# A change to a kernel

A Trainium2 kernel in Tile. Each change is traced through the code before it is run; then its result is given, and at the end why.

## The inputs

From the reference program:

~~~python
D_MODEL = 1024
BATCH = 1
SEQ = 512
DEPTH = 1
HEAD_DIM = 64
DIFF_HEADS = 4
DIFF_QK = 2 * HEAD_DIM
DIFF_V = 2 * HEAD_DIM
DIFF_WIDTH = DIFF_HEADS * DIFF_V
SWA_Q_HEADS = 8
SWA_KV_HEADS = 2
SWA_GROUP = SWA_Q_HEADS // SWA_KV_HEADS
SWA_WIDTH = SWA_Q_HEADS * HEAD_DIM
WINDOW = 128
BLOCK = 128
MIX_WIDTH = DIFF_WIDTH + SWA_WIDTH
N_ATT_HEADS = SWA_Q_HEADS + DIFF_HEADS
COL_DQ = DIFF_HEADS * DIFF_QK
COL_DK = DIFF_HEADS * DIFF_QK
COL_DV = DIFF_HEADS * DIFF_V
COL_SQ = SWA_Q_HEADS * HEAD_DIM
COL_SK = SWA_KV_HEADS * HEAD_DIM
COL_SV = SWA_KV_HEADS * HEAD_DIM
IN_WIDTH = COL_DQ + COL_DK + COL_DV + COL_SQ + COL_SK + COL_SV
SPLITS = (COL_DQ, COL_DQ + COL_DK, COL_DQ + COL_DK + COL_DV, COL_DQ + COL_DK + COL_DV + COL_SQ, COL_DQ + COL_DK + COL_DV + COL_SQ + COL_SK)
PEER_HEADS = 8
N_KEYS = 128
N_EXPERTS = N_KEYS * N_KEYS
PEER_QUERY = 256
PEER_HALF = PEER_QUERY // 2
PEER_TOPK = 16
PEER_CHUNK = 128
LN_EPS = 1e-5
DEEPNORM_ALPHA = (2 * DEPTH) ** 0.25
def setup_inputs(seed: int = 0) -> dict:
    key = jax.random.key(seed)
    ks = jax.random.split(key, 20)
    f32 = jnp.float32
    def nrm(k, shape, s):
        return jax.random.normal(k, shape, f32) * s
    col = jnp.arange(IN_WIDTH)
    is_v = ((col >= SPLITS[1]) & (col < SPLITS[2])) | (col >= SPLITS[4])
    col_scale = jnp.where(is_v, DEEPNORM_BETA, 1.0).astype(f32)
    L, D = DEPTH, D_MODEL
    return {
        "x": nrm(ks[0], (BATCH, SEQ, D), 1.0),
        "c": nrm(ks[1], (BATCH, D), 1.0),
        "w_ada": nrm(ks[2], (L, D, 6 * D), D ** -0.5),
        "b_ada": nrm(ks[3], (L, 6 * D), 0.01),
        "w_in": nrm(ks[4], (L, D, IN_WIDTH), D ** -0.5) * col_scale,
        "lambda_q1": nrm(ks[5], (L, HEAD_DIM), 0.1),
        "lambda_k1": nrm(ks[6], (L, HEAD_DIM), 0.1),
        "lambda_q2": nrm(ks[7], (L, HEAD_DIM), 0.1),
        "lambda_k2": nrm(ks[8], (L, HEAD_DIM), 0.1),
        "subln_g": 1.0 + nrm(ks[9], (L, DIFF_V), 0.02),
        "sinks": nrm(ks[10], (L, SWA_Q_HEADS), 0.5),
        "w_out": nrm(ks[11], (L, MIX_WIDTH, D), MIX_WIDTH ** -0.5 * DEEPNORM_BETA),
        "ln1_g": 1.0 + nrm(ks[12], (L, D), 0.02),
        "ln1_b": nrm(ks[13], (L, D), 0.02),
        "w_pq": nrm(ks[14], (L, D, PEER_HEADS * PEER_QUERY), D ** -0.5),
        "sub_keys": nrm(ks[15], (L, PEER_HEADS, 2, N_KEYS, PEER_HALF), PEER_HALF ** -0.5),
        "u_tab": nrm(ks[16], (L, N_EXPERTS, D), D ** -0.5 * DEEPNORM_BETA),
        "v_tab": nrm(ks[17], (L, N_EXPERTS, D), DEEPNORM_BETA),
        "ln2_g": 1.0 + nrm(ks[18], (L, D), 0.02),
        "ln2_b": nrm(ks[19], (L, D), 0.02),
    }
def setup_inputs(seed=0):
    import zlib
    import numpy as np
    out = dict(_drawn_inputs(seed))
    spreads = {}
    factors = {'b_ada': 4.283,
     'lambda_q1': 8.0,
     'lambda_k1': 3.389,
     'lambda_q2': 4.881,
     'lambda_k2': 6.329,
     'subln_g': 7.271,
     'sinks': 5.878,
     'ln2_g': 2.909,
     'ln2_b': 2.842}
    for name, (base, spread) in spreads.items():
        noise = np.random.default_rng([zlib.crc32(name.encode()), seed]).standard_normal(out[name].shape)
        drawn = base * np.exp(spread * noise) if base else spread * noise
        out[name] = __import__('jax').numpy.asarray(drawn.astype(out[name].dtype))
    for name, factor in factors.items():
        out[name] = (out[name] * factor).astype(out[name].dtype)
    return out
~~~

## The kernel

This version passes the check below. Parts that the changes do not touch are left out, as marked.

~~~python
import math
from contextlib import ExitStack
import numpy as np
import concourse.bass as bass
import concourse.tile as tile
from concourse import mybir
from concourse.masks import make_identity
from concourse._compat import with_exitstack
F32 = mybir.dt.float32
F32R = mybir.dt.float32r
BF = mybir.dt.bfloat16
I32 = mybir.dt.int32
U32 = mybir.dt.uint32
AF = mybir.ActivationFunctionType
OP = mybir.AluOpType
AX = mybir.AxisListType
P = 128
D = 1024
S = 512
NT = S // P
KB = D // P
H = 8
K16 = 16
NKEY = 128
DT = NT - 1
TD = DT * P
TG = 16
NTG = TD // TG
EPS = 1e-5
ALPHA = 2.0 ** 0.25
LAM0 = 0.8 - 0.6 * math.exp(-0.0)
LOWEST = -3.0e38
NB = 32
GB = 8
NS = 80
GRATE = 0.54
HU = 64
T0U = P + HU
TU = S - T0U
LAST = 6
GBUF = 5
RA = 1.6
RB = 1.9
RV = 1.45
@with_exitstack
def layer(ctx: ExitStack, tc: tile.TileContext, A, out, dbg=None):
    nc = tc.nc
    dma = nc.sync.dma_start
    dbg = dbg or {}
    const = ctx.enter_context(tc.tile_pool(name="const", bufs=1))
    stream = ctx.enter_context(tc.tile_pool(name="stream", bufs=1))
    hpool = ctx.enter_context(tc.tile_pool(name="hpool", bufs=1))
    dram = ctx.enter_context(tc.tile_pool(name="dram", bufs=1, space=bass.MemoryType.DRAM))
    ident = const.tile([P, P], F32, name="ident")
    make_identity(nc, ident)
    iota = const.tile([P, P], F32, name="iota")
    mhalf = const.tile([P, 1], F32, name="mhalf")
    nc.vector.memset(mhalf, -0.5)
    modc = const.tile([P, 48], F32, name="modc")
    bada = const.tile([P, 48], F32, name="bada")
    x1_d = [dram.tile([P, D], F32, name=f"x1_d{t}") for t in range(NT)]
    h2_d = [dram.tile([P, D], F32, name=f"h2_d{t}") for t in range(2)]
    g2_d = dram.tile([1, D], F32, name="g2_d")
    a_d = [dram.tile([P, TU], F32, name=f"a_d{e}") for e in range(NS)]
    g_d = dram.tile([NTG, P, NKEY, TG], F32, name="g_d")
    pace = [None]
    def paced(ins):
        if pace[0] is not None:
            tc.add_manual_dep(ins.ins, pace[0].ins.name,
                              mybir.DependencyInfo(mybir.DependencyClass.NoSync, mybir.DependencyReason.DATA),
                              reason="spread over the blocks")
    def split(src, shape, eng_hi=None):
        hi = stream.tile(shape, F32R, name="hi", tag="hi", bufs=3)
        lo = stream.tile(shape, F32R, name="lo", tag="lo", bufs=3)
        nc.scalar.copy(hi, src)
        split.last = nc.vector.tensor_sub(lo, src, hi.bitcast(F32))
        return hi, lo
    def load_raw(src, shape):
        raw = stream.tile(shape, F32, name="raw", tag="raw", bufs=3)
        dma(raw, src)
        return raw
    def mm3(ps, lh, ll, rh, rl, first, last):
        nc.tensor.matmul(ps, lh, rh, start=first, stop=False)
        nc.tensor.matmul(ps, lh, rl, start=False, stop=False)
        nc.tensor.matmul(ps, ll, rh, start=False, stop=last)
    def rsqrt_eps(pool, src, n, scale=1.0):
        v = pool.tile([P, n], F32, name="rs_v", tag="rs_v", bufs=4)
        nc.vector.tensor_scalar(v, src, scale, EPS, op0=OP.mult, op1=OP.add)
        r = pool.tile([P, n], F32, name="rs_r", tag="rs_r", bufs=4)
        nc.gpsimd.tensor_tensor(r, v, mhalf.to_broadcast([P, n]), op=OP.pow)
        return r
    def normalize(pool, pre, half):
        st = pool.tile([P, 2, 6], F32, name="ln_st", tag="ln_st", bufs=2)
        for i in range(2):
            half(slice(i * 512, (i + 1) * 512), i)
            nc.vector.bn_stats(st[:, i, :], pre[:, i * 512:(i + 1) * 512])
        mv = pool.tile([P, 2], F32, name="ln_mv", tag="ln_mv", bufs=2)
        nc.vector.bn_aggr(mv, st)
        r = rsqrt_eps(pool, mv[:, 1:2], 1)
        nc.vector.tensor_scalar(pre, pre, mv[:, 0:1], r, op0=OP.subtract, op1=OP.mult)
    hh = hpool.tile([P, KB, S], F32R, name="hh", tag="hh")
    hl = hpool.tile([P, KB, S], F32R, name="hl", tag="hl")
    pro = ExitStack()
    psA = pro.enter_context(tc.tile_pool(name="psA", bufs=8, space=bass.MemoryType.PSUM))
    def bank(shape=None):
        t = psA.tile([P, 512], F32, name="bank", tag="bank", bufs=8)
        return t
    def row_of(pool, cols, name):
        row = pool.tile([P, D], F32, name=name, tag=name)
        for g in range(2):
            ps = bank()
            for i in range(4):
                k = g * 4 + i
                nc.tensor.matmul(ps[:, i * P:(i + 1) * P], cols[:, k:k + 1].to_broadcast([P, P]), ident,
                                 start=True, stop=True)
            nc.scalar.copy(row[:, g * 512:(g + 1) * 512], ps)
        return row
    at_stack = ExitStack()
    mixp = at_stack.enter_context(tc.tile_pool(name="mixp", bufs=1, reuse_waits="tile"))
    mh = mixp.tile([P, KB, S], F32R, name="mh")
    ml = mixp.tile([P, KB, S], F32R, name="ml")
    gp_stack = ExitStack()
    at = gp_stack.enter_context(tc.tile_pool(name="at", bufs=1, reuse_waits="tile"))
    pg = gp_stack.enter_context(tc.tile_pool(name="pg", bufs=1, reuse_waits="tile"))
    csil = pg.tile([P, D], F32, name="csil")
    dma(csil, A["c"].partition_broadcast(P))
    nc.scalar.activation(csil, csil, AF.Silu)
    dma(bada, A["b_ada"])
    scale1 = const.tile([P, KB], F32, name="scale1")
    scale2 = const.tile([P, KB], F32, name="scale2")
    def gemv(which, b):
        n = which * KB + b
        c1 = slice(n, n + 1)
        w = pg.tile([P, D], F32, name="wada", tag="wada", bufs=3)
        dma(w, A["w_adaT"][n])
        junk = pg.tile([P, D], F32, name="junk", tag="junk", bufs=1)
        paced(nc.vector.scalar_tensor_tensor(junk, w, 1.0, csil, op0=OP.mult, op1=OP.mult, accum_out=modc[:, c1]))
        if which in (1, 4):
            sc = scale1 if which == 1 else scale2
            nc.vector.tensor_scalar(sc[:, b:b + 1], modc[:, c1], bada[:, c1], 1.0, op0=OP.add, op1=OP.add)
        else:
            nc.vector.tensor_add(modc[:, c1], modc[:, c1], bada[:, c1])
    def rest_mod():
        for w in (2, 4, 3, 5):
            for b in range(KB):
                gemv(w, b)
                yield
    def cols(which):
        return modc[:, which * KB:(which + 1) * KB]
    def drain(g, n=None):
        i = 0
        while n is None or i < n:
            try:
                next(g)
            except StopIteration:
                return False
            i += 1
        return True
    rest = rest_mod()
    dvn = at.tile([P, NT, 640], F32, name="dvn")
    def proj_T(src, pool, name, tag, bufs):
        hi, lo = split(load_raw(src, [P, KB, P]), [P, KB, P])
        ps = bank()
        for k in range(KB):
            mm3(ps, hi[:, k, :], lo[:, k, :], hh[:, k, :], hl[:, k, :], k == 0, k == KB - 1)
            if k % 2:
                yield
        t = pool.tile([P, S], F32, name=name, tag=tag, bufs=bufs)
        nc.scalar.copy(t, ps)
        return t
    pe_order = ExitStack()
    pe_order.enter_context(tc.manual_schedule(engines={mybir.EngineType.PE}))
    pv = [bank() for _ in range(NT)]
    pt4 = [bank() for _ in range(4)]
    for c in range(4):
        for j in range(2):
# ... lines 177 to 179 left out
            xt = pg.tile([P, S], F32, name="xt", tag="xt", bufs=2)
            dma(xt, A["xT"][:, k, :])
            if j == 0:
                dv_hl = split(load_raw(A["w_dv"][c], [P, 2, 512]), [P, 2, 512])
                t4_hl = split(load_raw(A["w_k4"][c], [P, 2, 512]), [P, 2, 512])
            nc.vector.tensor_scalar(xt, xt, scale1[:, k:k + 1], modc[:, k:k + 1], op0=OP.mult, op1=OP.add)
            nc.scalar.copy(hh[:, k, :], xt)
            nc.vector.tensor_sub(hl[:, k, :], xt, hh[:, k, :].bitcast(F32))
            for t in range(NT):
                ts_ = slice(t * P, (t + 1) * P)
                mm3(pv[t], hh[:, k, ts_], hl[:, k, ts_], dv_hl[0][:, j, :], dv_hl[1][:, j, :], k == 0, k == KB - 1)
            for t in range(4):
                ts_ = slice(t * P, (t + 1) * P)
                mm3(pt4[t], t4_hl[0][:, j, ts_], t4_hl[1][:, j, ts_], hh[:, k, :], hl[:, k, :], k == 0, k == KB - 1)
    qk4 = []
    for t in range(4):
        q = at.tile([P, S], F32, name="qk", tag="qk", bufs=6)
        nc.scalar.copy(q, pt4[t])
        qk4.append(q)
    for t in range(NT):
        nc.scalar.copy(dvn[:, t, 0:512], pv[t])
    dma(iota, A["iota"].partition_broadcast(P))
    subg = at.tile([P, P], F32, name="subg")
    dma(subg, A["subln_g"].partition_broadcast(P))
    nc.vector.tensor_scalar_mul(subg, subg, 1.0 - LAM0)
    sink = at.tile([P, 8], F32, name="sink")
    dma(sink, A["sinks"].partition_broadcast(P))
    lv = at.tile([P, 4, 64], F32, name="lv")
    dma(lv, A["lam"].partition_broadcast(P))
    lj = at.tile([P, 64], F32, name="lj")
    ls = at.tile([P, 2], F32, name="ls")
    for i in range(2):
        nc.vector.scalar_tensor_tensor(lj, lv[:, 2 * i, :], 1.0, lv[:, 2 * i + 1, :], op0=OP.mult, op1=OP.mult,
                                       accum_out=ls[:, i:i + 1])
    nc.scalar.activation(ls, ls, AF.Exp)
    nlam = at.tile([P, 1], F32, name="nlam")
    nc.vector.scalar_tensor_tensor(nlam, ls[:, 1:2], -LAM0, ls[:, 0:1], op0=OP.add, op1=OP.subtract)
    def to_mix_T(k, m):
        ps = bank()
        for t in range(NT):
            nc.tensor.transpose(ps[:, t * P:(t + 1) * P], m[:, t, :], ident)
        nc.scalar.copy(mh[:, k, :], ps)
        nc.vector.tensor_sub(ml[:, k, :], ps, mh[:, k, :].bitcast(F32))
    def small(name, shape):
        return at.tile(shape, F32, name=name, tag=name, bufs=3)
    def diff_a(h, dq, dk):
        bias = at.tile([P, S], F32, name="dbias", tag="dbias", bufs=2)
# ... lines 227 to 229 left out
        av = at.tile([P, 10, P], F32, name="a", tag="a", bufs=2)
        for qb in (3, 2, 1, 0):
            nk = (qb + 1) * P
            sm = []
            hs = slice(2 * qb, 2 * qb + 2)
            for m in range(2):
                j = 2 * qb + m
                rows = slice(64 * m, 64 * m + 64)
                ps = bank()
                nc.tensor.matmul(ps[:, :nk], dq[rows, qb * P:nk], dk[rows, :nk], start=True, stop=True)
                s = at.tile([P, S], F32, name="s", tag="s", bufs=4)
                pace[0] = nc.vector.tensor_tensor_reduce(s[:, :nk], ps[:, :nk], bias[:, (3 - qb) * P:], op0=OP.add, op1=OP.max,
                                               scale=0.125, scalar=LOWEST, accum_out=mx[:, j:j + 1])
                sm.append(s)
            fill()
            nc.vector.tensor_scalar_mul(nmx[:, hs], mx[:, hs], -1.0)
# ... lines 246 to 250 left out
            nc.vector.scalar_tensor_tensor(cc[:, qb:qb + 1], z[:, 2 * qb:2 * qb + 1], rz[:, 2 * qb + 1:2 * qb + 2],
                                           nlam, op0=OP.mult, op1=OP.mult)
            o0 = qb * (qb + 1) // 2
            a = av[:, o0:o0 + qb + 1, :].rearrange("p k c -> p (k c)")
            nc.vector.scalar_tensor_tensor(a, sm[1][:, :nk], cc[:, qb:qb + 1], sm[0][:, :nk],
                                           op0=OP.mult, op1=OP.add)
        return av, rz
    def diff_av(h, po, qb, aT):
        for kb in range(qb + 1):
            nc.tensor.matmul(po[:, qb * P:(qb + 1) * P], aT[:, kb * P:(kb + 1) * P],
                             dvn[:, kb, h * P:(h + 1) * P], start=(kb == 0), stop=(kb == qb))
    def diff_b(h, st):
# ... lines 263 to 265 left out
        o = at.tile([P, NT, P], F32, name="o", tag="o", bufs=2)
        po = bank()
        for qb in (3, 2, 1, 0):
# ... lines 269 to 273 left out
            aT = at.tile([P, S], F32, name="aT", tag="aT", bufs=3)
# ... lines 275 to 281 left out
        for qb in range(NT):
            oj = at.tile([P, P], F32, name="oj", tag="oj", bufs=1)
# ... lines 284 to 286 left out
        for qb in range(NT):
            nc.vector.scalar_tensor_tensor(o[:, qb, :], o[:, qb, :], r[:, qb:qb + 1], subg, op0=OP.mult, op1=OP.mult)
        return h, o
    def swa_a(j, sq, sk):
        bias = at.tile([P, 2, 256], F32, name="wbias", tag="wbias", bufs=2)
# ... lines 292 to 295 left out
        av = at.tile([P, NT, 2, 256], F32, name="a", tag="a", bufs=2)
        for qb in range(NT):
# ... lines 298 to 301 left out
            for g in range(2):
                rows = slice(64 * g, 64 * g + 64)
                pg_ = pss[g][:, :nk]
                nc.tensor.matmul(pg_, sq[rows, qb * P:(qb + 1) * P], sk[rows, k0 * P:(qb + 1) * P],
                                 start=True, stop=True)
            for g in range(2):
                pg_ = pss[g][:, :nk]
                pace[0] = nc.vector.tensor_tensor_reduce(s[:, g, :nk], pg_, bias[:, g, 256 - nk:], op0=OP.add, op1=OP.max,
                                               scale=0.125, scalar=LOWEST, accum_out=mx[:, qb, g:g + 1])
            if qb % 2:
# ... lines 312 to 322 left out
    def swa_av(po, qb, aT):
        k0 = max(qb - 1, 0)
        nkb = qb + 1 - k0
        for g in range(2):
            for kb in range(nkb):
                c0 = qb * P + 64 * g
                nc.tensor.matmul(po[:, c0:c0 + 64], aT[:, g, kb * P:(kb + 1) * P],
                                 dvn[:, k0 + kb, 512 + 64 * g:576 + 64 * g], start=(kb == 0), stop=(kb == nkb - 1))
    def swa_b(j, st):
        av, rz = st
        pend = None
        o = at.tile([P, NT, P], F32, name="o", tag="o", bufs=2)
        po = bank()
        for qb in range(NT):
# ... lines 337 to 344 left out
            aT = at.tile([P, 2, 256], F32, name="waT", tag="aT", bufs=3)
# ... lines 346 to 359 left out
    def out_mm(t, ks):
        ts_ = slice(t * P, (t + 1) * P)
        if t not in pw:
            pw[t] = [bank() for _ in range(2)]
        for k in ks:
            for f in range(2):
                fs = slice(f * 512, (f + 1) * 512)
                mm3(pw[t][f], mh[:, k, ts_], ml[:, k, ts_], wo[k][0][:, fs], wo[k][1][:, fs], k == 0, k == KB - 1)
            yield
    def qk(b):
        return proj_T(A["w_inT"][b], at, "qk", "qk", 6)
# ... lines 371 to 386 left out
    def fill():
        quota[0] += quota[1]
        while quota[0] >= 1.0:
            quota[0] -= 1.0
            if not drain(flow, 1):
                return
# ... lines 393 to 409 left out
    lt = at_stack.enter_context(tc.tile_pool(name="lt", bufs=1, reuse_waits="tile"))
    for k in range(KB):
        raw = load_raw(A["w_out"][k], [P, D])
        hi = lt.tile([P, D], F32R, name=f"wo_h{k}")
        lo = lt.tile([P, D], F32R, name=f"wo_l{k}")
        nc.scalar.copy(hi, raw)
        nc.vector.tensor_sub(lo, raw, hi.bitcast(F32))
        wo.append((hi, lo))
    ln1g = lt.tile([P, D], F32, name="ln1g")
    dma(ln1g, A["ln1_g"].partition_broadcast(P))
    ln1b = lt.tile([P, D], F32, name="ln1b")
    dma(ln1b, A["ln1_b"].partition_broadcast(P))
    lnc = lt.tile([P, 2, KB], F32, name="lnc")
    dma(lnc, A["ln1_c"])
    hs_c = lt.tile([P, 2, KB], F32, name="hs_c")
# ... lines 425 to 428 left out
    h2h = hpool.tile([P, KB, S], F32R, name="h2h", tag="hh")
    h2l = hpool.tile([P, KB, S], F32R, name="h2l", tag="hl")
    def post_ln(t):
        pre = lt.tile([P, D], F32, name="pre", tag="pre", bufs=2)
        xt = lt.tile([P, D], F32, name="xin", tag="xin", bufs=2)
        dma(xt, A["x"][t])
        def half(s, i):
            nc.vector.tensor_mul(pre[:, s], pw[t][i], g1row[:, s])
            nc.vector.scalar_tensor_tensor(pre[:, s], xt[:, s], ALPHA, pre[:, s], op0=OP.mult, op1=OP.add)
        normalize(lt, pre, half)
        return pre, xt
    def post_T(t, pre):
        for g in range(2):
            ps = bank()
            for j in range(4):
                k = 4 * g + j
                nc.tensor.transpose(ps[:, j * P:(j + 1) * P], pre[:, k * P:(k + 1) * P], ident)
            hT = lt.tile([P, 4, P], F32, name="hT", tag="hT", bufs=2)
            for j in range(4):
                k = 4 * g + j
                nc.scalar.activation(hT[:, j, :], ps[:, j * P:(j + 1) * P], AF.Identity,
                                     bias=hs_c[:, 1, k:k + 1], scale=hs_c[:, 0, k:k + 1])
            d = (slice(None), slice(4 * g, 4 * g + 4), slice(t * P, (t + 1) * P))
            nc.scalar.copy(h2h[d], hT)
            nc.vector.tensor_sub(h2l[d], hT, h2h[d].bitcast(F32))
    def post_x(t, pre, x1):
        nc.vector.tensor_mul(x1, pre, ln1g)
        nc.vector.tensor_add(x1, x1, ln1b)
        dma(x1_d[t], x1)
        if "x1" in dbg:
            dma(dbg["x1"][t * P:(t + 1) * P, :], x1)
        if t == 0:
            rows2.append(row_of(lt, scale2, "sc2row"))
            rows2.append(row_of(lt, cols(3), "sh2row"))
        if t < 2:
            n = P if t == 0 else HU
            nc.vector.tensor_mul(pre[0:n], x1[0:n], rows2[0][0:n])
            nc.vector.tensor_add(pre[0:n], pre[0:n], rows2[1][0:n])
            dma(h2_d[t][0:n], pre[0:n])
        if t == 1:
            g2row = row_of(lt, cols(5), "sc2row")
            dma(g2_d, g2row[0:1, :])
    rows2 = []
    ln = {}
# ... lines 473 to 490 left out
    gath = ctx.enter_context(tc.tile_pool(name="gath", bufs=1, reuse_waits="tile"))
    sel_stack = ExitStack()
    sel = sel_stack.enter_context(tc.tile_pool(name="sel", bufs=1, reuse_waits="tile"))
    vals = sel.tile([P, NT, 16, K16], F32, name="vals")
    idxs = sel.tile([P, NT, 16, K16], U32, name="idxs")
    lev = sel.tile([P, K16, K16], BF, name="lev")
    nc.vector.tensor_copy(lev, iota[:, 0:K16, None].to_broadcast([P, K16, K16]))
    def top16(src, v, ix):
        nc.vector.max(v[:, 0:8], src)
        nc.vector.max_index(ix[:, 0:8], v[:, 0:8], src)
        nc.vector.match_replace(src, v[:, 0:8], src, LOWEST)
        nc.vector.max(v[:, 8:16], src)
        nc.vector.max_index(ix[:, 8:16], v[:, 8:16], src)
    q_stack = ExitStack()
    pq = q_stack.enter_context(tc.tile_pool(name="pq", bufs=1, reuse_waits="tile"))
    skT = pq.tile([P, 16, NKEY], F32, name="skT")
    dma(skT, A["skT"])
    def scores(b, qT):
        ps = bank()
        for t in range(NT):
            nc.tensor.matmul(ps[:, t * P:(t + 1) * P], qT[:, t * P:(t + 1) * P], skT[:, b, :], start=True, stop=True)
        so = pq.tile([P, NT, NKEY], F32, name="so", tag="so", bufs=4)
        nc.scalar.copy(so.rearrange("p t n -> p (t n)"), ps)
        for t in (1, 2, 3, 0):
            top16(so[:, t, :], vals[:, t, b, :], idxs[:, t, b, :])
    early = {}
    def u_split(e):
        return split(load_raw(A["u_T"][e], [P, KB, P]), [P, KB, P])
    prev = None
    for b in range(16):
        raw = load_raw(A["w_pqT"][b], [P, KB, P])
        hi, lo = split(raw, [P, KB, P])
        ps = bank()
        for k in range(KB):
            mm3(ps, hi[:, k, :], lo[:, k, :], h2h[:, k, :], h2l[:, k, :], k == 0, k == KB - 1)
        qT = pq.tile([P, S], F32, name="qT", tag="qT", bufs=3)
# ... lines 527 to 534 left out
    pro.close()
    psB_stack = ExitStack()
    psq = [psB_stack.enter_context(tc.tile_pool(name="psB", bufs=1, space=bass.MemoryType.PSUM, reuse_waits="tile")), 4, 4]
    ring_stack = ExitStack()
    ring = ring_stack.enter_context(tc.tile_pool(name="ring", bufs=1, side="right", reuse_waits="tile"))
    acts = {}
    pace_next = [pace[0]]
    def accbank():
        return psq[0].tile([P, 512], F32, name="acc", tag="acc", bufs=psq[2])
    def topk(t, pool):
        v4 = vals[:, t].rearrange("p (h two) k -> p h two k", two=2)
        ixb = sel.tile([P, H, 2, K16], BF, name="ixb", tag="ixb", bufs=1)
        nc.vector.tensor_copy(ixb, idxs[:, t].rearrange("p (h two) k -> p h two k", two=2))
        cand = sel.tile([P, H, 80], F32, name="cand", tag="cand", bufs=1)
        nc.vector.tensor_tensor(cand[:, :, 0:16], v4[:, :, 0, 0:1].to_broadcast([P, H, 16]), v4[:, :, 1, :], op=OP.add)
        nc.vector.tensor_tensor(cand[:, :, 16:72].rearrange("p h (a b) -> p h a b", b=8),
                                v4[:, :, 0, 1:8, None].to_broadcast([P, H, 7, 8]),
                                v4[:, :, 1, None, 0:8].to_broadcast([P, H, 7, 8]), op=OP.add)
        nc.vector.tensor_tensor(cand[:, :, 72:80], v4[:, :, 0, 8:16], v4[:, :, 1, 0:1].to_broadcast([P, H, 8]),
                                op=OP.add)
        yield 1.1
        tv = sel.tile([P, H, K16], F32, name="tv", tag="tv", bufs=1)
        tp = sel.tile([P, H, K16], U32, name="tp", tag="tp", bufs=1)
# ... lines 558 to 560 left out
        pf = sel.tile([P, H, K16], F32, name="pf", tag="pf", bufs=1)
        pu = sel.tile([P, H, K16], U32, name="pu", tag="pu", bufs=1)
        ex = sel.tile([P, H, K16], F32, name="ex", tag="ex", bufs=1)
        qf = sel.tile([P, H, K16], F32, name="qf", tag="qf", bufs=1)
        ab = sel.tile([P, 2, H, K16], BF, name="ab", tag="ab", bufs=1)
        nc.vector.tensor_copy(pf, tp)
        nc.vector.tensor_scalar(pu, pf, 8.0, 8.0, op0=OP.max, op1=OP.subtract)
        nc.vector.tensor_scalar(pu, pu, 3, None, op0=OP.logical_shift_right)
        nc.vector.tensor_copy(qf, pu)
        nc.vector.tensor_scalar(ex, pf, 72.0, 0.0, op0=OP.subtract, op1=OP.max)
        nc.vector.tensor_add(ab[:, 0], qf, ex)
        nc.vector.scalar_tensor_tensor(ex, qf, 8.0, ex, op0=OP.mult, op1=OP.add)
        nc.vector.tensor_scalar(qf, pf, 16.0, 8.0, op0=OP.is_ge, op1=OP.mult)
        nc.vector.tensor_sub(pf, pf, qf)
        nc.vector.tensor_sub(ab[:, 1], pf, ex)
        yield 1.8
        i01 = sel.tile([P, 2, H, K16], F32, name=f"i01_{t}")
        for s in range(2):
            ixx = pool.tile([P, H, K16, K16], BF, name="ixx", tag="go", bufs=2)
            nc.scalar.copy(ixx, ixb[:, :, s, :, None].to_broadcast([P, H, K16, K16]))
            eq = pool.tile([P, H, K16, K16], BF, name="eq", tag="go", bufs=2)
# ... lines 582 to 590 left out
        g = sel.tile([P, H, K16], F32, name=f"g{t}")
        nc.vector.tensor_sub(g, tv, tv[:, :, 0:1].to_broadcast([P, H, K16]))
        nc.scalar.activation(g, g, AF.Exp)
        zg = sel.tile([P, H], F32, name="zg", tag="zg", bufs=1)
        nc.vector.tensor_reduce(zg, g, axis=AX.X, op=OP.add)
        nc.vector.reciprocal(zg, zg)
        nc.vector.tensor_mul(g, g, zg[:, :, None].to_broadcast([P, H, K16]))
        yield 1.0
        return i01, g
    iota8 = sel.tile([P, P, 8], BF, name="iota8")
    nc.scalar.copy(iota8, iota[:, :, None].to_broadcast([P, P, 8]))
    def make_g(t, pool):
        i01, g = best[t]
        ps = accbank()
        nc.tensor.transpose(ps[:, 0:P], i01[:, 0].rearrange("p h k -> p (h k)"), ident)
        nc.tensor.transpose(ps[:, P:2 * P], i01[:, 1].rearrange("p h k -> p (h k)"), ident)
        nc.tensor.transpose(ps[:, 2 * P:3 * P], g.rearrange("p h k -> p (h k)"), ident)
        iT = pool.tile([P, 3, P], F32, name="iT", tag="iT", bufs=1)
        nc.scalar.copy(iT.rearrange("p a t -> p (a t)"), ps[:, :3 * P])
        iTb = pool.tile([P, P], BF, name="iTb", tag="iTb", bufs=1)
        nc.scalar.copy(iTb, ps[:, :P])
        for tg in range(P // TG):
            stage = pool.tile([P, NKEY, TG], F32, name="stage", tag="stage", bufs=2)
            for q in range(TG // 8):
                t0 = tg * TG + q * 8
                oh0 = pool.tile([P, P, 8], BF, name="oh0", tag="oh0", bufs=2)
                nc.vector.tensor_tensor(oh0, iTb[:, None, t0:t0 + 8].to_broadcast([P, P, 8]), iota8, op=OP.is_equal)
                oh1 = pool.tile([P, 8, P], F32, name="oh1", tag="oh1", bufs=2)
                nc.vector.tensor_tensor(oh1, iT[:, 1, t0:t0 + 8, None].to_broadcast([P, 8, P]),
                                        iota[:, None, :].to_broadcast([P, 8, P]), op=OP.is_equal)
                go = pool.tile([P, 8, P], F32, name="go", tag="go", bufs=2)
                for i in range(8):
                    nc.scalar.activation(go[:, i, :], oh0[:, :, i], AF.Copy, scale=iT[:, 2, t0 + i:t0 + i + 1])
                for u in range(2):
                    ps = accbank()
                    for i in range(4):
                        nc.tensor.matmul(ps[:, i * P:(i + 1) * P], oh1[:, 4 * u + i, :], go[:, 4 * u + i, :],
                                         start=True, stop=True)
                    w = q * 8 + u * 4
                    nc.scalar.copy(
                        stage[:, :, w:w + 4].rearrange("p i t -> p t i"), ps.rearrange("p (t i) -> p t i", t=4))
                if q < TG // 8 - 1:
                    yield
            dma(g_d[(t - 1) * (P // TG) + tg], stage)
            yield
    best = {}
    budget = [0.0]
    acc0 = gath.tile([P, D], F32, name="acc0")
    h2n = gath.tile([P, D], F32, name="h2n")
    w0 = gath.tile([P, P], F32, name="w0")
    weighted = []
    def numbers(t):
        i01, g = best[t]
        ef = gath.tile([P, P], F32, name="ef", tag="ef", bufs=1)
        nc.vector.scalar_tensor_tensor(ef, i01[:, 0].rearrange("p h k -> p (h k)"), float(NKEY),
                                       i01[:, 1].rearrange("p h k -> p (h k)"), op0=OP.mult, op1=OP.add)
        ei = gath.tile([P, P], I32, name=f"ei{t}")
        nc.vector.tensor_copy(ei, ef)
        return ei
    def all_topk(pool):
        for t in (1, 2, 3, 0):
            best[t] = yield from topk(t, pool)
            if t < 2:
                lists[t] = numbers(t)
                if t == 0:
                    nc.vector.tensor_copy(w0, best[0][1].rearrange("p h k -> p (h k)"))
                yield 0.5
    def all_g(pool, tk):
        for t in (2, 3):
            while t not in best:
                budget[0] -= next(tk, 0.0)
            yield from make_g(t, pool)
        while not weighted:
            yield
        yield from make_g(1, pool)
    lists = {}
    def fetch(tab, idx, j):
        b = gath.tile([P, D], F32, name="gb", tag="gb", bufs=GBUF)
        nc.gpsimd.indirect_dma_start(out=b, out_offset=None, in_=A[tab],
                                     in_offset=bass.IndirectOffsetOnAxis(ap=idx[:, j:j + 1], axis=0))
        return b
    def dot(b, acc):
        paced(nc.vector.scalar_tensor_tensor(b, b, 1.0, h2n, op0=OP.mult, op1=OP.mult, accum_out=acc))
    def gather_part():
        ei = lists[1]
        eip = gath.tile([P, HU], I32, name="eip")
# ... lines 677 to 680 left out
        dots = gath.tile([P, HU], F32, name="dots1")
# ... lines 682 to 685 left out
        far = gath.tile([P, HU], F32, name="far")
        dma(far[0:HU], dots[HU:P])
        g = best[1][1].rearrange("p h k -> p (h k)")
        nc.vector.tensor_mul(g[0:HU, 0:HU], g[0:HU, 0:HU], dots[0:HU])
        nc.vector.tensor_mul(g[0:HU, HU:P], g[0:HU, HU:P], far[0:HU])
        weighted.append(True)
        yield 0.3
    def gather_tile():
        ei = lists[0]
        dots = gath.tile([P, P], F32, name="dots0")
# ... lines 696 to 701 left out
        for j in range(P):
            b = fetch("v_tab", ei, j)
            if j == 0:
                paced(nc.vector.tensor_scalar_mul(acc0, b, w0[:, 0:1]))
            else:
                paced(nc.vector.scalar_tensor_tensor(acc0, b, w0[:, j:j + 1], acc0, op0=OP.mult, op1=OP.add))
            yield 1.2
    def gathers():
        yield from gather_part()
        while 0 not in lists:
            yield None
        yield from gather_tile()
    def pull(gen, us):
        while us > 0:
            try:
                cost = next(gen)
            except StopIteration:
                return us
            if cost is None:
                return 0.0
            us -= cost
        return us
    def u_block(e):
        hi, lo = early.pop(e) if e in early else u_split(e)
        ps = psq[0].tile([P, TU], F32, name="st", tag="st", bufs=psq[1])
        for k in range(KB):
            mm3(ps, hi[:, k, :], lo[:, k, :], h2h[:, k, T0U:], h2l[:, k, T0U:], k == 0, k == KB - 1)
        pace[0], pace_next[0] = pace_next[0], split.last
        if NB <= e < NB + NS:
            a = ring.tile([P, TU], F32, name="a_s", tag="a_s", bufs=3)
        elif e < NB:
            a = ring.tile([P, TU], F32, name="a_r", tag="a_r", bufs=NB)
        else:
            a = late[0].tile([P, TU], F32, name="a_l", tag="a_l", bufs=NKEY - NB - NS)
        nc.scalar.activation(a, ps, AF.Gelu)
        acts[e] = a
    def keep(e):
        if NB <= e < NB + NS:
            nc.scalar.dma_start(a_d[e - NB], acts[e])
            acts[e] = None
    g_stack = ExitStack()
    gp = g_stack.enter_context(tc.tile_pool(name="gp", bufs=1, reuse_waits="tile"))
    tk = all_topk(gp)
    gg = all_g(gp, tk)
    c1 = c2 = 0.0
    gt = gathers()
    late = []
    for e in range(NKEY):
        if e == NB + NS:
            pull(tk, 1e9)
            while not weighted:
                next(gt)
            drain(gg)
            g_stack.close()
            sel_stack.close()
            late.append(ctx.enter_context(tc.tile_pool(name="late", bufs=1, reuse_waits="tile")))
        u_block(e)
        keep(e)
        if e < NB + NS:
            budget[0] = pull(tk, budget[0] + (2.6 if 1 not in best else 1.6 if 2 not in best else 0.7))
        if 2 in best and e < NB + NS:
            c1 += GRATE
            while c1 >= 1.0:
                c1 -= 1.0
                drain(gg, 1)
        if 1 in lists:
            c2 = pull(gt, c2 + (RA if not weighted else RB))
    psB_stack.close()
    psq[:] = ctx.enter_context(tc.tile_pool(name="psC", bufs=1, space=bass.MemoryType.PSUM, reuse_waits="tile")), 2, 6
    v_stack = ExitStack()
    vp = v_stack.enter_context(tc.tile_pool(name="vp", bufs=1, reuse_waits="tile"))
    pacc = [[accbank() for _ in range(2)] for _ in range(DT)]
    order = list(range(NB)) + list(range(NB + NS, NKEY)) + list(range(NB, NB + NS))
    def g_load(e):
        if e // GB % 2 == 0:
            gl = vp.tile([P, NTG, GB * TG], F32, name="gl", tag="gl", bufs=1)
        else:
            gl = hpool.tile([P, NTG, GB * TG], F32, name="gl2", tag="hh")
        nc.scalar.dma_start(gl, g_d.rearrange("g p i t -> p g (i t)")[:, :, e * TG:(e + GB) * TG])
        return gl
    gls = {order[0]: g_load(order[0])}
    def v_block(n):
        e = order[n]
        gl = gls[e - e % GB]
        raw = load_raw(A["v_blk"][e], [P, D])
        if n < NKEY - 4:
            hi, lo = split(raw, [P, D])
        else:
            hi, lo = (b[:, n - NKEY + 4, :] for b in tail[1:])
            nc.scalar.copy(hi, raw)
            nc.vector.tensor_sub(lo, raw, hi.bitcast(F32))
        a = acts.pop(e)
        if a is None:
            a = vp.tile([P, TU], F32, name="a_b", tag="a_b", bufs=4)
            dma(a, a_d[e - NB])
        w = vp.tile([P, TD], F32, name="w", tag="w", bufs=2)
        i = e % GB
        nc.scalar.copy(w[:, 0:HU].rearrange("p (g t) -> p g t", t=TG), gl[:, 0:HU // TG, i * TG:(i + 1) * TG])
        nc.vector.tensor_mul(w[:, HU:].rearrange("p (g t) -> p g t", t=TG), a.rearrange("p (g t) -> p g t", t=TG),
                             gl[:, HU // TG:, i * TG:(i + 1) * TG])
        wp, nb = (vp, 4) if n < NKEY - 3 else (tail[0], 3)
        wh = wp.tile([P, TD], F32R, name="wh", tag="wh", bufs=nb)
        wl = wp.tile([P, TD], F32R, name="wl", tag="wl", bufs=nb)
        nc.scalar.copy(wh, w)
        pace[0], pace_next[0] = pace_next[0], nc.vector.tensor_sub(wl, w, wh.bitcast(F32))
        return n, hi, lo, wh, wl
    def v_mm(t, n, hi, lo, wh, wl, halves=(0, 1)):
        ts_ = slice(t * P, (t + 1) * P)
        for f in halves:
            fs = slice(f * 512, (f + 1) * 512)
            mm3(pacc[t][f], wh[:, ts_], wl[:, ts_], hi[:, fs], lo[:, fs], n == 0, n == NKEY - 1)
    c2 = 0.0
    tail = [None]
    last = []
    for n in range(NKEY):
        if n % GB == 0 and n + GB < NKEY:
            gls[order[n + GB]] = g_load(order[n + GB])
        c2 = pull(gt, c2 + RV)
        if n == NKEY - 16:
            ring_stack.close()
            fin = ctx.enter_context(tc.tile_pool(name="fin", bufs=1, side="right", reuse_waits="tile"))
            tail[0] = fin
            g2r, ln2g, ln2b = (fin.tile([P, D], F32, name=nm) for nm in ("g2r", "ln2g", "ln2b"))
            dma(g2r, g2_d[0].partition_broadcast(P))
            dma(ln2g, A["ln2_g"].partition_broadcast(P))
            dma(ln2b, A["ln2_b"].partition_broadcast(P))
            xr = [fin.tile([P, D], F32, name=f"xr{t}") for t in range(NT)]
            for t in range(NT):
                dma(xr[t], x1_d[t])
            pre = [h2n] + [fin.tile([P, D], F32, name=f"pre{t}") for t in range(DT)]
            hi4 = hpool.tile([P, 4, D], F32R, name="hi4", tag="hh")
            lo4 = hpool.tile([P, 4, D], F32R, name="lo4", tag="hl")
            tail += [hi4, lo4]
        if n == NKEY - 12:
            pull(gt, 1e9)
            def finish(t, src):
                def half(s, f):
                    nc.vector.tensor_mul(pre[t][:, s], src[f], g2r[:, s])
                    nc.vector.scalar_tensor_tensor(pre[t][:, s], xr[t][:, s], ALPHA, pre[t][:, s],
                                                   op0=OP.mult, op1=OP.add)
                normalize(vp, pre[t], half)
                for f in range(2):
                    fs = slice(f * 512, (f + 1) * 512)
                    nc.vector.tensor_mul(pre[t][:, fs], pre[t][:, fs], ln2g[:, fs])
                    nc.vector.tensor_add(pre[t][:, fs], pre[t][:, fs], ln2b[:, fs])
                    dma(out[t][:, fs], pre[t][:, fs])
            finish(0, (acc0[:, 0:512], acc0[:, 512:1024]))
        blk = v_block(n)
        if n < NKEY - LAST:
            for t in range(DT):
                v_mm(t, *blk)
        else:
            last.append(blk)
    for t in range(DT):
        for f in range(2):
            for blk in last:
                v_mm(t, *blk, halves=(f,))
        finish(t + 1, pacc[t])
    v_stack.close()
def layout(inp):
    c = np.ascontiguousarray
# ... lines 863 to 870 left out
    def kblk(w):
        n = w.shape[1] // P
        return c(w.reshape(KB, P, n, P).transpose(2, 1, 0, 3))
    qk = [w_in[:, 0:1024]]
    sq = w_in[:, 1536:2048].reshape(D, 2, 4, 64)
    qk.append(sq.transpose(0, 2, 1, 3).reshape(D, 512))
    qk.append(w_in[:, 2048:2304])
    arr["w_inT"] = kblk(np.concatenate(qk, axis=1))
    arr["w_dv"] = c(w_in[:, 1024:1536].reshape(4, 2, P, 512).transpose(0, 2, 1, 3))
# ... lines 880 to 887 left out
    arr["ln1_c"] = c(np.stack([np.asarray(inp[k])[0].reshape(KB, P).T for k in ("ln1_g", "ln1_b")], axis=1))
    for k in ("ln1_g", "ln1_b", "ln2_g", "ln2_b"):
        arr[k] = c(np.asarray(inp[k])[0])
    arr["w_pqT"] = kblk(np.asarray(inp["w_pq"])[0])
    arr["skT"] = c(np.asarray(inp["sub_keys"])[0].reshape(16, NKEY, P).transpose(2, 0, 1))
    u = np.asarray(inp["u_tab"])[0]
    v = np.asarray(inp["v_tab"])[0]
    arr["u_tab"] = c(u)
    arr["v_tab"] = c(v)
    arr["u_T"] = c(u.reshape(NKEY, P, KB, P).transpose(0, 3, 2, 1))
    arr["v_blk"] = c(v.reshape(NKEY, P, D))
    arr["iota"] = np.arange(P, dtype=np.float32)
    slopes = np.exp2((-8.0 * np.arange(1, 13) / 12).astype(np.float32)).astype(np.float32)
# ... lines 901 to 907 left out
def build(arrays, dbg_shapes=None):
    import concourse.bacc as _bacc
    nc = _bacc.Bacc("TRN2", target_bir_lowering=False, num_devices=1)
    A = {n: nc.dram_tensor(n, a.shape, mybir.dt.from_np(a.dtype), kind="ExternalInput").ap()
         for n, a in arrays.items()}
    out = nc.dram_tensor("out", (NT, P, D), F32, kind="ExternalOutput").ap()
    dbg = {n: nc.dram_tensor(n, s, F32, kind="ExternalOutput").ap() for n, s in (dbg_shapes or {}).items()}
    with tile.TileContext(nc) as tc:
        layer(tc, A, out, dbg)
    return nc
def kernel(**inputs):
    from concourse.bass_utils import run_bass_kernel_spmd as _run
    arrays = layout(inputs)
    nc = build(arrays)
    r = _run(nc, [arrays], core_ids=[0])
    return r.results[0]["out"].reshape(1, S, D)
~~~

## The check

Each version is built for the chip and then run in the instruction-level simulator with its race detector on. The run must end, and the outputs must be finite and agree with the reference within bounds. A version can fail by a data race, a semaphore race, a deadlock, NaN or inf, wrong values, a read of memory that it has not written, or a refusal by the build. The simulator fills memory that was never written with NaN and refuses most reads of bytes that still belong to an earlier tile. Tile gives a tile its slot at its first write; tiles of one tag take their slots in the order in which the code first writes them, while other ready work may be reordered; a deadlock over slots is found when the kernel is built.

## Change 1, to the kernel above

~~~diff
--- before.py
+++ after.py
@@ -33,7 +33,7 @@
 NB = 32
 GB = 8
 NS = 80
-GRATE = 0.54
+GRATE = 0.56
 HU = 64
 T0U = P + HU
 TU = S - T0U
@@ -41,7 +41,9 @@
 GBUF = 5
 RA = 1.6
 RB = 1.9
-RV = 1.45
+RV = 1.55
+GP = 6
+AHEAD = 3
 @with_exitstack
 def layer(ctx: ExitStack, tc: tile.TileContext, A, out, dbg=None):
     nc = tc.nc
@@ -75,10 +77,16 @@
         nc.scalar.copy(hi, src)
         split.last = nc.vector.tensor_sub(lo, src, hi.bitcast(F32))
         return hi, lo
+    queue = []
     def load_raw(src, shape):
         raw = stream.tile(shape, F32, name="raw", tag="raw", bufs=3)
-        dma(raw, src)
+        queue.append(dma(raw, src))
         return raw
+    def queued(ins, back=1):
+        tc.add_manual_dep(ins.ins, queue[-back].ins.name,
+                          mybir.DependencyInfo(mybir.DependencyClass.NoSync, mybir.DependencyReason.DATA),
+                          reason="behind the block's load")
+        return ins
     def mm3(ps, lh, ll, rh, rl, first, last):
         nc.tensor.matmul(ps, lh, rh, start=first, stop=False)
         nc.tensor.matmul(ps, lh, rl, start=False, stop=False)
@@ -89,7 +97,7 @@
         r = pool.tile([P, n], F32, name="rs_r", tag="rs_r", bufs=4)
         nc.gpsimd.tensor_tensor(r, v, mhalf.to_broadcast([P, n]), op=OP.pow)
         return r
-    def normalize(pool, pre, half):
+    def normalize(pool, pre, half, raw=False):
         st = pool.tile([P, 2, 6], F32, name="ln_st", tag="ln_st", bufs=2)
         for i in range(2):
             half(slice(i * 512, (i + 1) * 512), i)
@@ -97,6 +105,8 @@
         mv = pool.tile([P, 2], F32, name="ln_mv", tag="ln_mv", bufs=2)
         nc.vector.bn_aggr(mv, st)
         r = rsqrt_eps(pool, mv[:, 1:2], 1)
+        if raw:
+            return mv, r
         nc.vector.tensor_scalar(pre, pre, mv[:, 0:1], r, op0=OP.subtract, op1=OP.mult)
     hh = hpool.tile([P, KB, S], F32R, name="hh", tag="hh")
     hl = hpool.tile([P, KB, S], F32R, name="hl", tag="hl")
@@ -631,7 +641,7 @@
                         stage[:, :, w:w + 4].rearrange("p i t -> p t i"), ps.rearrange("p (t i) -> p t i", t=4))
                 if q < TG // 8 - 1:
                     yield
-            dma(g_d[(t - 1) * (P // TG) + tg], stage)
+            nc.scalar.dma_start(g_d[(t - 1) * (P // TG) + tg], stage)
             yield
     best = {}
     budget = [0.0]
@@ -746,6 +756,19 @@
     c1 = c2 = 0.0
     gt = gathers()
     late = []
+    order = list(range(NB)) + list(range(NB + NS, NKEY)) + list(range(NB, NB + NS))
+    v_stack = ExitStack()
+    gls = {}
+    gv = g_d.rearrange("g p i t -> p g (i t)")
+    def g_piece(m, i):
+        e = order[m]
+        if i == 0:
+            if m // GB % 2 == 0:
+                gls[e] = vp.tile([P, NTG, GB * TG], F32, name="gl", tag="gl", bufs=1)
+            else:
+                gls[e] = hpool.tile([P, NTG, GB * TG], F32, name="gl2", tag="hh")
+        gs = slice(i * NTG // GP, (i + 1) * NTG // GP)
+        queued(dma(gls[e][:, gs], gv[:, gs, e * TG:(e + GB) * TG]))
     for e in range(NKEY):
         if e == NB + NS:
             pull(tk, 1e9)
@@ -755,10 +778,13 @@
             g_stack.close()
             sel_stack.close()
             late.append(ctx.enter_context(tc.tile_pool(name="late", bufs=1, reuse_waits="tile")))
+            vp = v_stack.enter_context(tc.tile_pool(name="vp", bufs=1, reuse_waits="tile"))
         u_block(e)
+        if 0 <= e - NKEY + 2 * GP + 1 < 2 * GP and (e - NKEY) % 2:
+            g_piece(0, (e - NKEY + 2 * GP + 1) // 2)
         keep(e)
         if e < NB + NS:
-            budget[0] = pull(tk, budget[0] + (2.6 if 1 not in best else 1.6 if 2 not in best else 0.7))
+            budget[0] = pull(tk, budget[0] + (2.6 if 1 not in best else 1.2 if 2 not in best else 0.7))
         if 2 in best and e < NB + NS:
             c1 += GRATE
             while c1 >= 1.0:
@@ -768,18 +794,7 @@
             c2 = pull(gt, c2 + (RA if not weighted else RB))
     psB_stack.close()
     psq[:] = ctx.enter_context(tc.tile_pool(name="psC", bufs=1, space=bass.MemoryType.PSUM, reuse_waits="tile")), 2, 6
-    v_stack = ExitStack()
-    vp = v_stack.enter_context(tc.tile_pool(name="vp", bufs=1, reuse_waits="tile"))
     pacc = [[accbank() for _ in range(2)] for _ in range(DT)]
-    order = list(range(NB)) + list(range(NB + NS, NKEY)) + list(range(NB, NB + NS))
-    def g_load(e):
-        if e // GB % 2 == 0:
-            gl = vp.tile([P, NTG, GB * TG], F32, name="gl", tag="gl", bufs=1)
-        else:
-            gl = hpool.tile([P, NTG, GB * TG], F32, name="gl2", tag="hh")
-        nc.scalar.dma_start(gl, g_d.rearrange("g p i t -> p g (i t)")[:, :, e * TG:(e + GB) * TG])
-        return gl
-    gls = {order[0]: g_load(order[0])}
     def v_block(n):
         e = order[n]
         gl = gls[e - e % GB]
@@ -793,7 +808,7 @@
         a = acts.pop(e)
         if a is None:
             a = vp.tile([P, TU], F32, name="a_b", tag="a_b", bufs=4)
-            dma(a, a_d[e - NB])
+            queued(dma(a, a_d[e - NB]), AHEAD)
         w = vp.tile([P, TD], F32, name="w", tag="w", bufs=2)
         i = e % GB
         nc.scalar.copy(w[:, 0:HU].rearrange("p (g t) -> p g t", t=TG), gl[:, 0:HU // TG, i * TG:(i + 1) * TG])
@@ -814,20 +829,18 @@
     tail = [None]
     last = []
     for n in range(NKEY):
-        if n % GB == 0 and n + GB < NKEY:
-            gls[order[n + GB]] = g_load(order[n + GB])
         c2 = pull(gt, c2 + RV)
         if n == NKEY - 16:
             ring_stack.close()
             fin = ctx.enter_context(tc.tile_pool(name="fin", bufs=1, side="right", reuse_waits="tile"))
             tail[0] = fin
             g2r, ln2g, ln2b = (fin.tile([P, D], F32, name=nm) for nm in ("g2r", "ln2g", "ln2b"))
-            dma(g2r, g2_d[0].partition_broadcast(P))
-            dma(ln2g, A["ln2_g"].partition_broadcast(P))
-            dma(ln2b, A["ln2_b"].partition_broadcast(P))
+            queued(dma(g2r, g2_d[0].partition_broadcast(P)))
+            queued(dma(ln2g, A["ln2_g"].partition_broadcast(P)))
+            queued(dma(ln2b, A["ln2_b"].partition_broadcast(P)))
             xr = [fin.tile([P, D], F32, name=f"xr{t}") for t in range(NT)]
             for t in range(NT):
-                dma(xr[t], x1_d[t])
+                queued(dma(xr[t], x1_d[t]))
             pre = [h2n] + [fin.tile([P, D], F32, name=f"pre{t}") for t in range(DT)]
             hi4 = hpool.tile([P, 4, D], F32R, name="hi4", tag="hh")
             lo4 = hpool.tile([P, 4, D], F32R, name="lo4", tag="hl")
@@ -839,14 +852,18 @@
                     nc.vector.tensor_mul(pre[t][:, s], src[f], g2r[:, s])
                     nc.vector.scalar_tensor_tensor(pre[t][:, s], xr[t][:, s], ALPHA, pre[t][:, s],
                                                    op0=OP.mult, op1=OP.add)
-                normalize(vp, pre[t], half)
+                mv, r = normalize(vp, pre[t], half, raw=True)
                 for f in range(2):
                     fs = slice(f * 512, (f + 1) * 512)
-                    nc.vector.tensor_mul(pre[t][:, fs], pre[t][:, fs], ln2g[:, fs])
-                    nc.vector.tensor_add(pre[t][:, fs], pre[t][:, fs], ln2b[:, fs])
+                    nc.vector.scalar_tensor_tensor(pre[t][:, fs], pre[t][:, fs], mv[:, 0:1], ln2g[:, fs],
+                                                   op0=OP.subtract, op1=OP.mult)
+                    nc.vector.scalar_tensor_tensor(pre[t][:, fs], pre[t][:, fs], r, ln2b[:, fs],
+                                                   op0=OP.mult, op1=OP.add)
                     dma(out[t][:, fs], pre[t][:, fs])
             finish(0, (acc0[:, 0:512], acc0[:, 512:1024]))
         blk = v_block(n)
+        if n % GB < GP and n - n % GB + GB < NKEY:
+            g_piece(n - n % GB + GB, n % GB)
         if n < NKEY - LAST:
             for t in range(DT):
                 v_mm(t, *blk)
~~~

### Trace

1. Hunks in order.
 - Constants: `GRATE` 0.56, `RV` 1.55, new `GP = 6`, `AHEAD = 3`.
 - `load_raw` records its DMA in `queue`; `queued` adds a NoSync edge to a recorded load.
 - `normalize` gains `raw=True`, returning `mv, r` before the last `tensor_scalar`.
 - `make_g` stores `stage` to `g_d` from the ACT queue.
 - `order`, `v_stack`, `gls`, `gv` and `g_piece` move before the u loop; `g_piece` loads a sixth of a `gl` (vp) or `gl2` (hpool, tag `hh`) on SP.
 - `vp` opens at `e == 112`; the first group is loaded during the u loop; a topk budget goes from 1.6 to 1.2.
 - `g_load` and its calls go. `a_b` and the fin loads become `queued`.
 - `finish` uses two `scalar_tensor_tensor` per half; later groups load after `v_block(n)`.

2. Trips of the first group. `0 <= e - 128 + 13 < 12` gives e = 115..126, and `(e - NKEY) % 2` is 1 in Python for odd negatives, so e = 115, 117, 119, 121, 123, 125. The index is 0, 1, 2, 3, 4, 5. All six pieces are issued, and piece 0, which creates the tile, comes first. `vp` exists from e = 112, before 115.

3. Coverage. `NTG = 384/16 = 24`, so `gs` runs 0:4, 4:8, …, 20:24, with no gap. Each destination is `[P,4,128]`; the source `gv[:, gs, e*16:(e+8)*16]` is `[P,4,128]` of a last dim of 2048. The largest start is e = 120, which ends at 2048. In bounds.

4. Is `g_d` complete before piece 0? At e = 112 the code runs `pull(tk, 1e9)`, `while not weighted: next(gt)` and `drain(gg)`. All of tiles 2, 3 and 1 are therefore traced as writes before the first traced read. The writes are now on ACT and the reads on SP, but `g_d` is a pool tile, so the read-after-write wait is generated, and a wait on the completion semaphore is what the Trainium skill's DMA page asks between two dependent DMAs. `gv` is a view taken before the first write. Slower or faster `GRATE` and budget only move work before the same forced drain.

5. Later groups. In trip n, `g_piece(n - n%8 + 8, n%8)` runs for n%8 = 0..5. n = 0: m = 8, odd group, `gl2` in slot `hh`, whose previous holder `h2h` is read last by `u_block(127)`. n = 8: m = 16, `gl` with one buffer, previous readers `v_block(0..7)`, all traced. n = 40: m = 48, `order[48] = 32`, 48//8 = 6, even, as 32//8 = 4 was. n = 112: m = 120, `order[120] = 104`, odd both ways. n = 120..127: 128 < 128 fails, so none. `v_block` looks up `e - e%8`; every group start in `order` (0..24, 112, 120, 32..104) is a multiple of 8, so the key exists. Pieces 0–5 of a group are traced by n%8 = 5, before the first reader at the next n%8 = 0.

6. The `hh` slot at the end. `hi4` is now obtained by `tile()` at the top of n = 112, before `gl2` of m = 120 is obtained after `v_block(112)`. Does `hi4` take the slot first? Slots go at first write: `gl2` is written at n = 112, `hi4` at n = 124 (`n - NKEY + 4 == 0`). So `gl2` precedes, as in the passing code. `hi4` must then wait for `v_block(127)` to read `gl2`.

7. Does the new edge on `a_b` close a cycle through that wait? `v_block(127)` reads `gl2` in `w`, and its multiply needs `a_b(127)`. The edge is to `queue[-3]` after `load_raw(127)` was appended: that is raw 125. Raw 125 takes the slot of raw 122, freed by split 122, whose `hi` takes the slot of `hi` 119, freed by ordinary matmuls of n = 119, which are before the held last six. So raw 125 does not need `hi4`. Raw 127 does: it takes raw 124's slot, which frees only when `hi4` is written. With a back of 1 the chain would close; with 3 it does not. The other buffers: `w` has 2, released by `wh`/`wl`; `wh` of 121..124 uses vp's four, 125..127 the three of `tail[0]`; `a_b(127)` takes the slot of 123. All move without `hi4`. The cycle stays open.

8. Other queued edges. `g_piece(120, i)` follows raw 112+i, which needs only split 109+i. The fin loads follow raw 111, since they are traced before `load_raw(112)`; their memory is mostly the ring, whose last `a_r` reader is `v_block(31)`. In the u loop a piece follows the last raw load traced; its memory waits for gp/sel tiles whose users are traced earlier. Every edge points back in program order, and both ends are on SP, so a NoSync edge is only an issue order; data still gets its own waits. `queue` is never empty there, since the w_dv load appended first. The objects returned must carry `.ins`, as those of `paced` do.

9. Pools. At e = 112 the left side holds late, then vp, in the former order; only a PSUM pool, psC, moved after vp. Ring, late, vp, gath, stream and hpool already lived together during the v loop, and vp's tags have the same sizes, so the SBUF peak does not rise. `v_stack.close()` still precedes ctx's closing of late. psB and ring were already closed in different orders, so no single order over spaces is needed.

10. ACT as issuer of `stage`. The transfer waits for the ACT copies that filled it, two buffers recycle on completion, and ACT may start plain HWDGE transfers (the DMA page allows it for ACT and SP). `keep` already does so. `stage` is 128 partitions with contiguous 8 KiB rows, far from 65,535 descriptors per engine. Nothing the DMA waits for lies behind it by data dependence. Left-out lines of `make_g` are none around the store; `gather_part` and `topk` are partly left out and not judged.

11. Arithmetic of `finish`. Before: `(pre - mean) * r`, then `* g`, then `+ b`. After: `(pre - mean) * g`, then `* r + b`. Same value up to rounding. `mv[:, 0:1]` and `r` are fp32 `[P,1]` scalars in SBUF, legal for this instruction on VectorE (`cc[:, qb:qb + 1]` is used so in `diff_a`). Both tiles are written by `bn_aggr` and the pow before use; tags have 2 and 4 buffers, and each is read within its own `finish`. The tensor inputs all start at partition 0, so the quadrant hazard does not arise. `rsqrt_eps` is reached before the `raw` return. `post_ln` keeps the default path.

12. `RV` 1.55 pulls the gathers faster; `pull(gt, 1e9)` at n = 116 still ends them before `finish(0)` overwrites `h2n`. `paced` edges use earlier `pace[0]` values.

13. Forecast: no fault was found. The riskiest access is `a_b(127)` on SP against the `hh` slot handed from `gl2` to `hi4`; `queued(dma(a, a_d[e - NB]), AHEAD)` with AHEAD = 3 ties it to raw 125 and leaves it free. The next is the early read of `g_d`, closed by `drain(gg)` at e = 112. A residual risk is a slot deadlock from the scheduler's order on SP. A pass is expected.

Verdict before the run: it passes the check (chance of passing: 83 in 100).

### Result

The version passed the check. It also gave the right result on a Trainium2 chip.

## Why change 1 passed

A near version deadlocked:

~~~text
DeadlockException: Deadlock detected!
Tile hi4_14685 (needed by I-15180, InstTensorCopy from kernel.py::805) is waiting for a slot of tag 'hh' of pool 'hpool' (bufs=1); all of that tag's slots are held by gl2_14702.
Tile raw_15217 (needed by I-15218, InstDMACopy from kernel.py::82) is waiting for a slot of tag 'raw' (without tag= or offset=, a tile's tag is its name) of pool 'stream' (bufs=3); all of that tag's slots are held by raw_15178, raw_15191, raw_15204.
If the tiles on a line above must be live at the same time, raise bufs= for their tag or give some of them another tag.
  line 937, in kernel: nc = build(arrays)
  line 931, in build: with tile.TileContext(nc) as tc:
~~~

From that version to this one:

~~~diff
--- before.py
+++ after.py
@@ -44,4 +44,5 @@
 RV = 1.55
 GP = 6
+AHEAD = 3
 @with_exitstack
 def layer(ctx: ExitStack, tc: tile.TileContext, A, out, dbg=None):
@@ -77,11 +78,11 @@
         split.last = nc.vector.tensor_sub(lo, src, hi.bitcast(F32))
         return hi, lo
-    queue = [None]
+    queue = []
     def load_raw(src, shape):
         raw = stream.tile(shape, F32, name="raw", tag="raw", bufs=3)
-        queue[0] = dma(raw, src)
+        queue.append(dma(raw, src))
         return raw
-    def queued(ins):
-        tc.add_manual_dep(ins.ins, queue[0].ins.name,
+    def queued(ins, back=1):
+        tc.add_manual_dep(ins.ins, queue[-back].ins.name,
                           mybir.DependencyInfo(mybir.DependencyClass.NoSync, mybir.DependencyReason.DATA),
                           reason="behind the block's load")
@@ -808,5 +809,5 @@
         if a is None:
             a = vp.tile([P, TU], F32, name="a_b", tag="a_b", bufs=4)
-            queued(dma(a, a_d[e - NB]))
+            queued(dma(a, a_d[e - NB]), AHEAD)
         w = vp.tile([P, TD], F32, name="w", tag="w", bufs=2)
         i = e % GB
~~~

The riskiest place is the end of the v loop, where the one `hh` slot passes from the last `gl2` to `hi4`. The copy of raw 124 into `hi4` must wait until `v_block(127)` has read `gl2`, and that multiply needs `a_b` of n = 127.

The near version ran `queued(dma(a, a_d[e - NB]))`, which put this load behind raw 127. Raw 127 needs a slot of `raw` (`bufs=3`), held by raw 124, 125 and 126, and raw 124's slot frees only after its copy into `hi4`. That closes the cycle. The message names both ends: `hi4_14685` waits for `gl2_14702`, and `raw_15217` for `raw_15178`, `raw_15191`, `raw_15204`. That these are 127 and 124 to 126, and that the `a_b` load is the unnamed link, follows from the code; the diff, in which only that load's edge changes in substance, bears it out.

Only the `a_b` edge changes in substance. `queue` becomes a list and `queued(dma(a, a_d[e - NB]), AHEAD)` with `AHEAD = 3` ties the load to raw 125. Raw 125 takes raw 122's slot, which `split` frees without `hi4`.

The deciding rule, that a tile waits until its tag has a free slot, is in the message; the order edge is in the code. The chip run also gave the right result.

The trace in hindsight. Step 7 decided it: it followed `a_b(127)` to raw 125 and said "With a back of 1 the chain would close", which is the near version's deadlock. Step 6 supplied the other half, `gl2` before `hi4` by first write, and the message agrees: `gl2_14702` holds the slot although `hi4_14685` has the lower number. Recounted: pieces at e = 115 to 125, `order[120]` = 104, `hi4` first written at n = 124, raw 125 after raw 122. The result settles step 13's doubt about a slot deadlock from SP's order, step 8's about the `.ins` objects, and step 9's about pool order. Step 10 left parts of `gather_part` and `topk` unjudged, and nothing rested on them.

To carry over. When a manual order edge puts a load behind another load of a small ring, follow the later load's slot back to the instruction that frees it, through the last trips where a tag changes hands, and check that this instruction does not need the data of the load being held back.
